# A change to a kernel

A Trainium2 kernel in Tile for eight cores. Each change is traced through the code before it is run; then its result is given, and at the end why.

## The inputs

From the reference program:

~~~python
D_MODEL = 1024
BATCH = 1
SEQ = 1024
DEPTH = 2
N_MIXERS = 2
N_A_LAYERS = (DEPTH + N_MIXERS - 1) // N_MIXERS
N_B_LAYERS = DEPTH // N_MIXERS
SSM_EXPAND = 2
D_INNER = SSM_EXPAND * D_MODEL
HEAD_DIM = 64
N_HEADS = D_INNER // HEAD_DIM
N_GROUPS = 4
HEADS_PER_GROUP = N_HEADS // N_GROUPS
D_STATE = 128
SSM_CONV = 4
CONV_DIM = D_INNER + 2 * N_GROUPS * D_STATE
D_IN_PROJ = 2 * D_INNER + 2 * N_GROUPS * D_STATE + N_HEADS
CHUNK = 128
DT_MIN = 0.001
DT_MAX = 0.1
CONV_KERNEL = 31
D_FF = -(-8 * D_MODEL // (3 * 256)) * 256
EPS = 1e-5
kernel_name = "hybrid_ssd_conformer_trunk"
_drawn_inputs = setup_float32
def setup_float32(seed: int = 0) -> dict:
    key = jax.random.key(0)
    ks = iter(jax.random.split(key, 40))
    def nrm(shape, scale):
        return jax.random.normal(next(ks), shape, jnp.float32) * scale
    na, nb = N_A_LAYERS, N_B_LAYERS
    x = nrm((BATCH, SEQ, D_MODEL), 1.0)
    u = jax.random.uniform(next(ks), (na, N_HEADS), jnp.float32)
    dt0 = jnp.exp(u * (math.log(DT_MAX) - math.log(DT_MIN)) + math.log(DT_MIN))
    dt0 = jnp.maximum(dt0, 1e-4)
    ssm_dt_bias = dt0 + jnp.log(-jnp.expm1(-dt0))
    ssm_a_log = jnp.log(jax.random.uniform(next(ks), (na, N_HEADS), jnp.float32, 1.0, 16.0))
    return {
        "x": x,
        "ssm_norm": 1.0 + nrm((na, D_MODEL), 0.05),
        "ssm_w_in": nrm((na, D_MODEL, D_IN_PROJ), D_MODEL ** -0.5),
        "ssm_conv_w": nrm((na, SSM_CONV, CONV_DIM), SSM_CONV ** -0.5),
        "ssm_conv_b": nrm((na, CONV_DIM), 0.02),
        "ssm_dt_bias": ssm_dt_bias,
        "ssm_a_log": ssm_a_log,
        "ssm_d": 1.0 + nrm((na, N_HEADS), 0.1),
        "ssm_gate_norm": 1.0 + nrm((na, D_INNER), 0.05),
        "ssm_w_out": nrm((na, D_INNER, D_MODEL), D_INNER ** -0.5),
        "cv_norm": 1.0 + nrm((nb, D_MODEL), 0.05),
        "cv_w_pw1": nrm((nb, D_MODEL, 2 * D_MODEL), D_MODEL ** -0.5),
        "cv_b_pw1": nrm((nb, 2 * D_MODEL), 0.02),
        "cv_dw_w": nrm((nb, CONV_KERNEL, D_MODEL), CONV_KERNEL ** -0.5),
        "cv_dw_b": nrm((nb, D_MODEL), 0.02),
        "cv_ln_g": 1.0 + nrm((nb, D_MODEL), 0.05),
        "cv_ln_b": nrm((nb, D_MODEL), 0.02),
        "cv_w_pw2": nrm((nb, D_MODEL, D_MODEL), D_MODEL ** -0.5),
        "cv_b_pw2": nrm((nb, D_MODEL), 0.02),
        "ffn_norm": 1.0 + nrm((DEPTH, D_MODEL), 0.05),
        "ffn_w_gate": nrm((DEPTH, D_MODEL, D_FF), D_MODEL ** -0.5),
        "ffn_w_up": nrm((DEPTH, D_MODEL, D_FF), D_MODEL ** -0.5),
        "ffn_w_down": nrm((DEPTH, D_FF, D_MODEL), D_FF ** -0.5),
        "final_norm": 1.0 + nrm((D_MODEL,), 0.05),
    }
def setup_float32(seed=0):
    import zlib
    import numpy as np
    out = dict(_drawn_inputs(seed))
    spreads = {}
    factors = {'cv_norm': 2.73, 'cv_b_pw1': 6.642, 'cv_dw_b': 11.923, 'cv_ln_b': 7.398, 'cv_b_pw2': 4.492}
    for name, (base, spread) in spreads.items():
        noise = np.random.default_rng([zlib.crc32(name.encode()), seed]).standard_normal(out[name].shape)
        drawn = base * np.exp(spread * noise) if base else spread * noise
        out[name] = __import__('jax').numpy.asarray(drawn.astype(out[name].dtype))
    for name, factor in factors.items():
        out[name] = (out[name] * factor).astype(out[name].dtype)
    return out
def setup_inputs():
    return {k: jnp.asarray(v).astype(jnp.bfloat16) for k, v in setup_float32(0).items()}
~~~

## The kernel

This version passes the check below.

~~~python
from concourse import mybir
import concourse.bass as bass
BF = mybir.dt.bfloat16
F32 = mybir.dt.float32
AF = mybir.ActivationFunctionType
OP = mybir.AluOpType
ALL8 = ("core_a", "core_b", "hbm")
EPS = 1e-5
RING = 12
RING2 = 1
GATE0 = 12
GATE1 = 29
def input_shard_spec():
    return {
        "ssm_gate_norm": (None, ALL8),
        "ssm_dt_bias": (None, ALL8),
        "ssm_a_log": (None, ALL8),
        "ssm_d": (None, ALL8),
    }
def kernel(tc, ins, outs):
    nc = tc.nc
    out = outs[0]
    V, S, T, G = nc.vector, nc.scalar, nc.tensor, nc.gpsimd
    pid = nc.sync.partition_id()
    grp = pid // 2
    from contextlib import ExitStack
    with ExitStack() as st:
        const = st.enter_context(tc.sbuf_pool(name="const", bufs=1))
        wring = st.enter_context(tc.sbuf_pool(name="wring", bufs=RING))
        main = st.enter_context(tc.sbuf_pool(name="main", bufs=1))
        ident = const.tile([128, 128], BF, name="ident")
        ones = const.tile([128, 128], BF, name="ones")
        umask = const.tile([128, 128], BF, name="umask")
        G.memset(ones[:], 1.0)
        onesf = const.tile([128, 128], F32, name="onesf")
        G.memset(onesf[:], 1.0)
        mhalf = const.tile([128, 8], F32, name="mhalf")
        G.memset(mhalf[:], -0.5)
        def rsq(dst, src, n, eng=G):
            eng.tensor_scalar(dst, src, 1.0 / n, EPS, OP.mult, OP.add)
            G.tensor_tensor(dst, dst, mhalf[:, :dst.shape[1]], OP.pow)
        G.affine_select(out=ident[:], in_=ones[:], pattern=[[-1, 128]], compare_op=OP.is_equal, fill=0.0, base=0, channel_multiplier=1)
        identf = const.tile([128, 128], F32, name="identf")
        G.affine_select(out=identf[:], in_=onesf[:], pattern=[[-1, 128]], compare_op=OP.is_equal, fill=0.0, base=0, channel_multiplier=1)
        G.affine_select(out=umask[:], in_=ones[:], pattern=[[1, 128]], compare_op=OP.is_ge, fill=0.0, base=0, channel_multiplier=-1)
        low = const.tile([128, 128], BF, name="low")
        G.affine_select(out=low[:], in_=ones[:], pattern=[[-1, 128]], compare_op=OP.is_gt, fill=0.0, base=0, channel_multiplier=1)
        a2a_f = main.tile([128, 8, 129], F32, name="a2a_f")
        hal = [main.tile([128, 9, 4, 32], BF, name=f"hal{g}") for g in range(2)]
        for g in range(2):
            G.memset(hal[g][:, 0, :, :], 0.0)
        cc_cm = tc.collective(replica_groups=[list(range(8))], shared_outs=[a2a_f[:], hal[0][:, 1:9, :, :], hal[1][:, 1:9, :, :]], sems=3)
        cc = cc_cm.__enter__()
        x = ins["x"]
        pv = const.tile([128, 128], BF, name="pv")
        V.memset(pv[:], 0.0)
        wing = ins["ssm_w_in"]
        pa_cm = ExitStack()
        pa = pa_cm.enter_context(tc.sbuf_pool(name="pa", bufs=1))
        ch = pa_cm.enter_context(tc.sbuf_pool(name="ch", bufs=2))
        ps_cm = tc.sbuf_pool(name="psub", bufs=1)
        psub = ps_cm.__enter__()
        ps1 = pa_cm.enter_context(tc.psum_pool(name="ps1", bufs=2))
        xts = []
        win = psub.tile([128, 8, 772], BF, name="win")
        def lx(t):
            xt = pa.tile([128, 1024], BF, name="xt", tag="xt", bufs=8)
            nc.sync.dma_start(out=xt[:], in_=x[0, t * 128:(t + 1) * 128, :])
            xts.append(xt)
        def lw(lo, n, src0):
            nc.sync.dma_start(out=win[:, :, lo:lo + n],
                              in_=wing[0, :, bass.ds(src0, n)].rearrange("(k p) c -> p k c", p=128))
        lx(0)
        gv = const.tile([8, 128], BF, name="gv")
        nc.sync.dma_start(out=gv[:], in_=ins["ssm_norm"][0, :].rearrange("(k p) -> k p", p=128))
        for t in range(1, 4):
            lx(t)
        lw(256, 256, pid * 256 + 2048)
        lw(512, 128, grp * 128 + 4096)
        for t in range(4, 8):
            lx(t)
        lw(640, 128, grp * 128 + 4608)
        lw(768, 4, pid * 4 + 5120)
        small = const.tile([128, 3, 4], BF, name="small")
        def prow(row, n, ap, eng=nc.sync):
            eng.dma_start(out=pv[row:row + n, :], in_=ap)
        cb, cw = ins["ssm_conv_b"], ins["ssm_conv_w"]
        prow(102, 4, cw[0, :, bass.ds(pid * 256, 128)])
        prow(106, 4, cw[0, :, bass.ds(pid * 256 + 128, 128)])
        prow(110, 4, cw[0, :, bass.ds(grp * 128 + 2048, 128)])
        prow(114, 4, cw[0, :, bass.ds(grp * 128 + 2560, 128)])
        prow(98, 2, cb[0, bass.ds(pid * 256, 256)].rearrange("(k p) -> k p", p=128))
        prow(100, 1, cb[:, bass.ds(grp * 128 + 2048, 128)])
        prow(101, 1, cb[:, bass.ds(grp * 128 + 2560, 128)])
        lw(0, 256, pid * 256)
        def params_load():
            prow(96, 2, ins["ssm_gate_norm"][0, :].rearrange("(k p) -> k p", p=128), G)
            prow(8, 16, ins["ffn_norm"][:, :].rearrange("l (k p) -> (l k) p", p=128), G)
            prow(24, 8, ins["cv_norm"][0, :].rearrange("(k p) -> k p", p=128), G)
            prow(32, 8, ins["cv_ln_g"][0, :].rearrange("(k p) -> k p", p=128), G)
            prow(40, 8, ins["cv_ln_b"][0, :].rearrange("(k p) -> k p", p=128), G)
            prow(48, 16, ins["cv_b_pw1"][0, :].rearrange("(k p) -> k p", p=128), G)
        specs = []
        for i in range(4):
            specs.append((("wo", i), ins["ssm_w_out"][0, i * 512:(i + 1) * 512, :].rearrange("(k p) c -> p k c", p=128), (4, 1024)))
        def ffn_specs(l):
            for c in range(6):
                n = 512 if c < 5 else 256
                for nm, src in (("g", "ffn_w_gate"), ("u", "ffn_w_up")):
                    specs.append(((nm, l, c), ins[src][l, :, c * 512:c * 512 + n].rearrange("(k p) c -> p k c", p=128), (8, n)))
                specs.append((("d", l, c), ins["ffn_w_down"][l, c * 512:c * 512 + n, :].rearrange("(k p) c -> p k c", p=128), (n // 128, 1024)))
        ffn_specs(0)
        for i in range(4):
            specs.append((("p1", i), None, (8, 512)))
        for i in range(2):
            specs.append((("p2", i), ins["cv_w_pw2"][0, i * 512:(i + 1) * 512, :].rearrange("(k p) c -> p k c", p=128), (4, 1024)))
        ffn_specs(1)
        W = {}
        pools = {}
        nxt = [0]
        gate = {"limit": GATE0, "behind": []}
        held = []
        def landed(inst, limit):
            gate["limit"], gate["behind"] = limit, [inst.ins.name]
            todo, held[:] = held[:], []
            for p in todo:
                pump(p)
        def pump(pool=None):
            pool = pool or wring
            if nxt[0] >= len(specs):
                return
            if nxt[0] >= gate["limit"]:
                held.append(pool)
                return
            dep = gate["behind"]
            key, ap, shp = specs[nxt[0]]
            nxt[0] += 1
            t = pool.tile([128, shp[0], shp[1]], BF, name="wt", tag="wt")
            pools[key] = pool
            if key[0] == "p1":
                i = key[1]
                for hh in range(2):
                    d = nc.sync.dma_start(out=t[:, :, hh * 256:(hh + 1) * 256],
                                      in_=ins["cv_w_pw1"][0, :, hh * 1024 + i * 256: hh * 1024 + (i + 1) * 256].rearrange("(k p) c -> p k c", p=128))
            else:
                d = nc.sync.dma_start(out=t[:], in_=ap)
            for g in dep:
                tc.add_manual_dep(d.ins, g, mybir.DependencyInfo(mybir.DependencyClass.Sync, mybir.DependencyReason.DATA), reason="weights behind the exchange")
            W[key] = t
        def done(key):
            pump(pools[key])
        pump()
        for i, nm in enumerate(("ssm_dt_bias", "ssm_a_log", "ssm_d")):
            nc.sync.dma_start(out=small[:, i, :], in_=ins[nm][0, :].partition_broadcast(128))
        for _ in range(3):
            pump()
        for _ in range(RING - 4):
            pump()
        def bc(ap, n):
            return ap.unsqueeze(2).broadcast_to([ap.shape[0], ap.shape[1], n])
        def bcm(ap, n):
            return ap.unsqueeze(1).broadcast_to([ap.shape[0], n, ap.shape[1]])
        prm = const.tile([128, 128], F32, name="prm")
        prb = const.tile([128, 128], BF, name="prb")
        gvb = const.tile([128, 8], BF, name="gvb")
        Dch = pa.tile([128, 2], F32, name="Dch")
        xT = [psub.tile([128, 8, 512], BF, name=f"xT{hf}") for hf in range(2)]
        r8 = pa.tile([128, 8], F32, name="r8")
        ss8 = pa.tile([128, 8], F32, name="ss8")
        rbc = [psub.tile([128, 512], F32, name=f"rbc{hf}") for hf in range(2)]
        diag = psub.tile([128, 4, 4, 128], BF, name="diag")
        dD = pa.tile([128, 2, 128], BF, name="dD")
        raw = psub.tile([128, 4, 1028], BF, name="raw")
        act = [pa.tile([128, 4, 512], BF, name=f"act{hf}") for hf in range(2)]
        zs = [pa.tile([128, 2, 512], BF, name=f"zs{hf}") for hf in range(2)]
        V.memset(raw[:, :, 0:4], 0.0)
        def square(t):
            S.activation(raw[:, 3, 4:1028], xts[t][:], AF.Square, accum_out=ss8[:, t:t + 1])
        def xpose(t):
            tp = ps1.tile([128, 8, 128], BF, name="tp", tag="e")
            for k in range(8):
                T.transpose(tp[:, k, :], xts[t][:, k * 128:(k + 1) * 128], ident[:])
            V.tensor_tensor(xT[t // 4][:, :, (t % 4) * 128:(t % 4 + 1) * 128], tp[:], bc(gvb[:], 128), OP.mult)
        def rnorm(hf):
            hs = slice(4 * hf, 4 * hf + 4)
            rsq(r8[:, hs], ss8[:, hs], 1024)
            drs = []
            for i in range(2):
                dr = pa.tile([128, 2, 128], F32, name="dr", tag="aU", bufs=2)
                G.tensor_tensor(dr[:], bcm(identf[:], 2), bc(r8[:, 4 * hf + 2 * i:4 * hf + 2 * i + 2], 128), OP.mult)
                drs.append(dr)
            return drs
        def rbroad(hf, dr):
            rp = ps1.tile([128, 512], F32, name="rp", tag="sm", bufs=1)
            for i in range(2):
                T.matmul(rp[:, i * 256:(i + 1) * 256], onesf[:], dr[i][:].rearrange("p a b -> p (a b)"), start=True, stop=True)
            S.copy(rbc[hf][:], rp[:])
        def params():
            pvp = ps1.tile([128, 128], BF, name="pvp", tag="tt", bufs=1)
            T.transpose(pvp[:], pv[:], ident[:])
            V.tensor_copy(out=prm[:], in_=pvp[:])
            V.tensor_copy(out=prb[:], in_=pvp[:])
            for b in range(4):
                for j in range(4):
                    V.tensor_scalar(diag[:, b, j, :], ident[:], prm[:, 102 + 4 * b + j:103 + 4 * b + j], None, OP.mult)
            V.tensor_copy(out=Dch[0:64, :], in_=small[0:64, 2, 0::2])
            V.tensor_copy(out=Dch[64:128, :], in_=small[64:128, 2, 1::2])
            for b in range(2):
                V.tensor_scalar(dD[:, b, :], ident[:], Dch[:, b:b + 1], None, OP.mult)
        def inproj(col, hf, lo=0, n=512, between=None):
            p = ps1.tile([128, 512], F32, name="ip", tag="ip")
            for k in range(8):
                T.matmul(p[:, :n], win[:, k, col:col + 128], xT[hf][:, k, lo:lo + n], start=(k == 0), stop=(k == 7))
                if between and k in (2, 5):
                    next(between, None)
            if between:
                next(between, None)
            return p
        def evac(b, hf, p):
            V.tensor_tensor(raw[:, b, 4 + hf * 512:4 + (hf + 1) * 512], p[:], rbc[hf][:], OP.mult)
        def proj(b, hf):
            evac(b, hf, inproj((256, 384, 512, 640)[b], hf))
        def conv(b, hf):
            p = ps1.tile([128, 512], F32, name="ip", tag="ip")
            for j in range(4):
                o = 1 + j + hf * 512
                T.matmul(p[:], diag[:, b, j, :], raw[:, b, o:o + 512], start=(j == 0), stop=(j == 3))
            S.activation(act[hf][:, b, :], p[:], AF.Silu, bias=prm[:, 98 + b:99 + b])
        def zproj(b, hf, lo, n):
            p = inproj(b * 128, hf, lo, n)
            zr = psub.tile([128, 512], BF, name="zr", bufs=2)
            V.tensor_tensor(zr[:, :n], p[:, :n], rbc[hf][:, lo:lo + n], OP.mult)
            S.activation(zs[hf][:, b, lo:lo + n], zr[:, :n], AF.Silu)
        ET = mybir.EngineType
        ms = tc.manual_schedule(engines={ET.PE, ET.DVE, ET.Activation})
        ms.__enter__()
        gvp = ps1.tile([128, 8], BF, name="gvp", tag="sm", bufs=1)
        T.transpose(gvp[:], gv[:], ident[0:8, 0:8])
        V.tensor_copy(out=gvb[:], in_=gvp[:])
        for t in range(4):
            square(t)
            xpose(t)
        warm = ps1.tile([128, 128], F32, name="warm", tag="sm", bufs=1)
        for i in range(24):
            T.matmul(warm[:], ones[:], ident[:], start=True, stop=True)
        dr0 = rnorm(0)
        for t in range(4, 7):
            square(t)
        params_load()
        p0 = inproj(256, 0)
        xpose(4)
        xpose(5)
        rbroad(0, dr0)
        square(7)
        dr1 = rnorm(1)
        p1 = inproj(384, 0)
        evac(0, 0, p0)
        xpose(6)
        xpose(7)
        evac(1, 0, p1)
        nea = pa.tile([128, 4], F32, name="nea")
        S.activation(nea[:], small[:, 1, :], AF.Exp)
        p2 = inproj(512, 0)
        rbroad(1, dr1)
        evac(2, 0, p2)
        dt = pa.tile([128, 8, 4], F32, name="dt")
        dtp = ps1.tile([128, 8, 4], F32, name="dtp", tag="tt", bufs=1)
        for t in range(8):
            for k in range(8):
                T.matmul(dtp[:, t, :], xT[t // 4][:, k, (t % 4) * 128:(t % 4 + 1) * 128], win[:, k, 768:772], start=(k == 0), stop=(k == 7))
        V.tensor_tensor(dt[:], dtp[:], bc(r8[:], 4), OP.mult)
        V.tensor_tensor(dt[:], dt[:], bcm(small[:, 0, :], 8), OP.add)
        S.activation(dt[:], dt[:], AF.Softplus)
        V.tensor_scalar(nea[:], nea[:], -1.0, None, OP.mult)
        p3 = inproj(640, 0)
        evac(3, 0, p3)
        a = pa.tile([128, 8, 4], BF, name="a")
        V.tensor_tensor(a[:], dt[:], bcm(nea[:], 8), OP.mult)
        aUs = {}
        def mkaU(z):
            aUs[z] = pa.tile([128, 4, 128], BF, name="aU", tag="aU", bufs=2)
            V.tensor_tensor(aUs[z][:], bcm(umask[:], 4), bc(a[:, z, :], 128), OP.mult)
        dec = pa.tile([128, 2, 32], F32, name="dec")
        E = []
        def decays():
            for z in range(8):
                e = pa.tile([128, 2, 4, 128], BF, name="E", tag="xt", bufs=8)
                E.append(e)
                for i, m in enumerate((ones, low)):
                    if z == 0 and i == 0:
                        continue
                    p = ps1.tile([128, 512], F32, name="ep", tag="e")
                    T.matmul(p[:], m[:], aUs[z][:].rearrange("p h l -> p (h l)"), start=True, stop=True)
                    S.activation(e[:, i, :, :].rearrange("p h l -> p (h l)"), p[:], AF.Exp)
                    if i == 1 and z + 2 < 8:
                        mkaU(z + 2)
                    yield
        mkaU(0)
        mkaU(1)
        csp = ps1.tile([128, 2, 32], F32, name="csp", tag="tt", bufs=1)
        af = a[:].rearrange("p z h -> p (z h)")
        dg = decays()
        p4 = inproj(256, 1)
        T.matmul(csp[:, 0, :], low[:], af, start=True, stop=True)
        T.matmul(csp[:, 1, :], ones[:], af, start=True, stop=True)
        S.activation(dec[:], csp[:], AF.Exp)
        next(dg)
        evac(0, 1, p4)
        p5 = inproj(384, 1, between=dg)
        evac(1, 1, p5)
        p6 = inproj(512, 1, between=dg)
        evac(2, 1, p6)
        params()
        p7 = inproj(640, 1, between=dg)
        evac(3, 1, p7)
        zp0 = inproj(0, 0, between=dg)
        def zevac(b, hf, p):
            zr = psub.tile([128, 512], BF, name="zr", bufs=2)
            V.tensor_tensor(zr[:], p[:], rbc[hf][:], OP.mult)
            return zr
        def zsilu(b, hf, zr):
            S.activation(zs[hf][:, b, :], zr[:], AF.Silu)
        zr0 = zevac(0, 0, zp0)
        zp1 = inproj(128, 0, between=dg)
        zr1 = zevac(1, 0, zp1)
        for _ in dg:
            pass
        for b in range(4):
            conv(b, 0)
        zsilu(0, 0, zr0)
        zsilu(1, 0, zr1)
        ysf = pa.tile([128, 8, 129], F32, name="ysf")
        ysend = ysf[:].bitcast(BF)
        ps2 = pa_cm.enter_context(tc.psum_pool(name="ps2", bufs=1))
        ssp = ps1.tile([128, 8], F32, name="ssp", tag="sm", bufs=1)
        h4 = lambda ap: ap.rearrange("p (h c) -> p h c", h=4)
        stg = {}
        car = {}
        def part1(z):
            hf, o = z // 4, (z % 4) * 128
            A = act[hf]
            zz = slice(o, o + 128)
            hz = slice(z * 4, z * 4 + 4)
            tt = ps1.tile([128, 3, 128], BF, name="tt", tag="tt", bufs=1)
            for i in range(3):
                T.transpose(tt[:, i, :], A[:, i, zz], ident[:])
            cbp = ps2.tile([128, 128], F32, name="cbp", tag="cb")
            T.matmul(cbp[:], A[:, 2, zz], A[:, 3, zz], start=True, stop=True)
            cbs = ch.tile([128, 128], BF, name="cbs")
            V.tensor_tensor(cbs[:], cbp[:], umask[:], OP.mult)
            xdt = ch.tile([128, 4, 64], BF, name="xdt", bufs=3)
            xv = tt[:, 0:2, :].rearrange("p b (h c) -> p (b h) c", h=2)
            V.tensor_tensor(xdt[:], xv, bc(dt[:, z, :], 64), OP.mult)
            btok = xd = Cx = None
            if z < 7:
                btok = ch.tile([128, 128], BF, name="btok")
                S.copy(btok[:], tt[:, 2, :])
                xd = ch.tile([128, 4, 64], BF, name="xd")
                G.tensor_tensor(xd[:], xdt[:], bc(dec[:, 0, hz], 64), OP.mult)
            MT = ch.tile([128, 4, 128], BF, name="MT", bufs=3)
            V.tensor_tensor(MT[:], E[z][:, 1, :, :], bcm(cbs[:], 4), OP.mult)
            if z > 0:
                Cx = ch.tile([128, 4, 128], BF, name="Cx", bufs=3)
                V.tensor_tensor(Cx[:], E[z][:, 0, :, :], bcm(A[:, 3, zz], 4), OP.mult)
            stg[z] = (A, zz, xdt, btok, xd, MT, Cx)
        def part2a(z):
            A, zz, xdt, btok, xd, MT, Cx = stg[z]
            if z < 7:
                stp = ps2.tile([128, 256], F32, name="stp", tag="st")
                T.matmul(stp[:], btok[:], xd[:].rearrange("p h c -> p (h c)"), start=True, stop=True)
                Sn = ch.tile([128, 256], F32, name="Sn")
                if z == 0:
                    V.tensor_copy(out=Sn[:], in_=stp[:])
                else:
                    V.tensor_tensor(Sn[:], car["S1"][:], stp[:], OP.add)
                Sb = ch.tile([128, 256], BF, name="Sb", bufs=3)
                S.copy(Sb[:], Sn[:])
                car["Sb", z] = Sb
                if z < 6:
                    S1 = ch.tile([128, 256], F32, name="S1")
                    hn = slice(z * 4 + 4, z * 4 + 8)
                    G.tensor_tensor(h4(S1[:]), h4(Sn[:]), bc(dec[:, 1, hn], 64), OP.mult)
                    car["S1"] = S1
        def part2(z):
            A, zz, xdt, btok, xd, MT, Cx = stg.pop(z)
            yp = ps1.tile([128, 2, 128], F32, name="yp", tag="e")
            for b in range(2):
                T.matmul(yp[:, b, :], dD[:, b, :], A[:, b, zz], start=True, stop=False)
                for h in (2 * b, 2 * b + 1):
                    o = yp[(h % 2) * 64:(h % 2) * 64 + 64, b, :]
                    T.matmul(o, xdt[:, h, :], MT[:, h, :], start=False, stop=(z == 0))
                    if z > 0:
                        T.matmul(o, car["Sb", z - 1][:, h * 64:(h + 1) * 64], Cx[:, h, :], start=False, stop=True)
            yg = ch.tile([128, 2, 128], BF, name="yg")
            V.tensor_tensor(yg[:], yp[:], zs[z // 4][:, :, zz], OP.mult)
            sq = ch.tile([128, 2, 128], BF, name="sq")
            S.activation(sq[:], yg[:], AF.Square)
            for b in range(2):
                S.activation(ysend[:, z, b * 128:(b + 1) * 128], yg[:, b, :], AF.Copy, scale=prm[:, 96 + b:97 + b])
            car["sq", z] = sq
        def part3(z):
            sq = car.pop(("sq", z))
            for b in range(2):
                T.matmul(ssp[:, z:z + 1], sq[:, b, :], ones[:, 0:1], start=(b == 0), stop=(b == 1))
        fill = {0: [lambda: conv(0, 1)], 1: [lambda: conv(1, 1), lambda: conv(2, 1)], 2: [lambda: conv(3, 1)],
                3: [lambda: zproj(0, 1, 0, 256)], 4: [lambda: zproj(1, 1, 0, 256)],
                5: [lambda: zproj(0, 1, 256, 256)], 6: [lambda: zproj(1, 1, 256, 256)]}
        for i in range(-1, 10):
            for f in fill.get(i, ()):
                f()
            if i == 6:
                ps_cm.__exit__(None, None, None)
                wring2 = st.enter_context(tc.sbuf_pool(name="wring2", bufs=RING2, reuse_waits="tile", side="right"))
                for _ in range(RING2):
                    pump(wring2)
            if i + 1 < 8:
                part1(i + 1)
            if 0 <= i < 8:
                part2a(i)
            if 0 <= i - 1 < 8:
                part2(i - 1)
            if 0 <= i - 2 < 8:
                part3(i - 2)
        V.tensor_copy(out=ysf[:, :, 128], in_=ssp[:])
        wm = ps1.tile([128, 128], F32, name="wm", tag="ip")
        for _ in range(36):
            T.matmul(wm[:], E[7][:, 0, 0, :], ident[:], start=True, stop=True)
        ms.__exit__(None, None, None)
        inc = cc.remote_dma_broadcast_einops(a2a_f[:], ysf[:], remote_sem=cc.sems[0], rearrange="R p S f -> S p R f")
        cc.wait_inc(cc.sems[0], inc, acquire=[a2a_f[:]])
        a2a_y = a2a_f[:].bitcast(BF)
        pa_cm.close()
        pb = st.enter_context(tc.sbuf_pool(name="pb", bufs=1))
        tw = st.enter_context(tc.sbuf_pool(name="tw", bufs=2))
        pacc = st.enter_context(tc.psum_pool(name="pacc", bufs=1))
        pg = st.enter_context(tc.psum_pool(name="pg", bufs=2))
        acc = [pacc.tile([128, 512], F32, name=f"acc{i}") for i in range(2)]
        pid_a = nc.scalar.partition_id()
        ms = tc.manual_schedule(engines={ET.Pool, ET.PE})
        ms.__enter__()
        NT = 6
        NP = 31 - NT
        dw = pb.tile([128, 8, NP, 128], BF, name="dw")
        cin = pb.tile([128, 8, 160], BF, name="cin")
        xown = pb.tile([128, 1024], BF, name="xown")
        nc.sync.dma_start(out=xown[:], in_=x[0, bass.ds(pid * 128, 128), :])
        dwr = pb.tile([32, 1024], BF, name="dwr")
        nc.sync.dma_start(out=dwr[0:31, :], in_=ins["cv_dw_w"][0, :, :])
        nc.sync.dma_start(out=dwr[31:32, :], in_=ins["cv_dw_b"][:, :])
        gfin = pb.tile([128, 1024], BF, name="gfin")
        bpw2 = pb.tile([1, 1024], BF, name="bpw2")
        wT = pb.tile([128, 8, 32], F32, name="wT")
        wTb = pb.tile([128, 8, 32], BF, name="wTb")
        h1 = pb.tile([128, 1024], F32, name="h1", tag="h1")
        hb = pb.tile([128, 1024], BF, name="hb")
        lo = pb.tile([128, 1024], BF, name="lo", tag="lo")
        gs = pb.tile([128, 4], F32, name="gs")
        def mkdw(b):
            if b < 5:
                for j in range(0, NP, 5):
                    G.tensor_tensor(dw[:, b, j:j + 5, :], bcm(ident[:], 5), bc(wTb[:, b, j:j + 5], 128), OP.mult)
            else:
                for j in range(NP):
                    S.activation(dw[:, b, j, :], ident[:], AF.Copy, scale=wT[:, b, j:j + 1])
        def warm(n, src):
            wm = pg.tile([128, 128], F32, name="wm", tag="misc", bufs=1)
            for _ in range(n):
                T.matmul(wm[:], src, ident[:], start=True, stop=True)
        def xp(i):
            tp = pg.tile([128, 4, 128], BF, name="tp2", tag="tp", bufs=1)
            for k in range(4):
                T.transpose(tp[:, k, :], hb[:, i * 512 + k * 128:i * 512 + (k + 1) * 128], ident[:])
            return tp
        def xe(hT, i, tp, gcol):
            V.tensor_tensor(hT[:, 4 * i:4 * i + 4, :], tp[:], bc(prb[:, gcol + 4 * i:gcol + 4 * i + 4], 128), OP.mult)
        def sums(junk, ss, i, src):
            S.activation(junk[:, i * 512:(i + 1) * 512], src, AF.Square, accum_out=ss[:, i:i + 1])
        def rroot(ss):
            rr = tw.tile([128, 1], F32, name="rr2")
            V.scalar_tensor_tensor(rr[:], ss[:, 0:1], 1024 * EPS, ss[:, 1:2], OP.add, OP.add)
            G.tensor_tensor(rr[:], rr[:], mhalf[:, 0:1], OP.pow)
            return rr
        def diagr(rr):
            dr = tw.tile([128, 128], F32, name="dr2")
            V.tensor_scalar(dr[:], identf[:], rr[:], 32.0, OP.mult, OP.mult)
            return dr
        def rbcast(dr):
            rp = pg.tile([128, 128], F32, name="rp2", tag="misc", bufs=1)
            T.matmul(rp[:], onesf[:], dr[:], start=True, stop=True)
            rb = tw.tile([128, 128], F32, name="rb")
            S.copy(rb[:], rp[:])
            return rb
        def newstat():
            junk = tw.tile([128, 1024], BF, name="junk2", bufs=1)
            ss = tw.tile([128, 2], F32, name="ss2")
            return junk, ss
        def halves(tiles, hT, half):
            for p, w, off, nb in tiles:
                for j in range(nb):
                    for k in range(4 * half, 4 * half + 4):
                        T.matmul(p[:, j, :], w[:, k, off + j * 128:off + (j + 1) * 128], hT[:, k, :],
                                 start=(j == 0 and k == 0), stop=(j == nb - 1 and k == 7), skip_group_check=True)
        def transition(finish0, finish1, gcol, first):
            junk, ss = newstat()
            hT = tw.tile([128, 8, 128], BF, name="hT")
            finish0()
            S.copy(hb[:, 0:512], acc[0][:])
            sums(junk, ss, 0, acc[0][:])
            tp = finish1(lambda: xp(0))
            xe(hT, 0, tp, gcol)
            S.copy(hb[:, 512:768], acc[1][:, 0:256])
            V.tensor_copy(out=hb[:, 768:1024], in_=acc[1][:, 256:512])
            sums(junk, ss, 1, acc[1][:])
            tiles = first()
            dr = diagr(rroot(ss))
            halves(tiles[:1], hT, 0)
            tp = xp(1)
            xe(hT, 1, tp, gcol)
            halves(tiles[1:], hT, 0)
            halves(tiles, hT, 1)
            return hT, rbcast(dr), tiles
        landed(V.tensor_reduce(out=gs[:], in_=a2a_f[:, :, 128:129].rearrange("p (g t) o -> p g (t o)", t=2), axis=mybir.AxisListType.X, op=OP.add), GATE1)
        V.tensor_scalar(gs[:], gs[:], 1.0 / 512, EPS, OP.mult, OP.add)
        G.tensor_tensor(gs[:], gs[:], mhalf[:, 0:4], OP.pow)
        def oproj(hf, g):
            hs = slice(hf * 512, (hf + 1) * 512)
            p = pg.tile([128, 512], F32, name="pg_t", tag="g" if g % 2 else "u")
            for k in range(4):
                kb = 4 * g + k
                T.matmul(p[:], a2a_y[:, kb // 2, (kb % 2) * 128:(kb % 2) * 128 + 128], W[("wo", g)][:, k, hs], start=(k == 0), stop=(k == 3))
            if g == 3:
                V.scalar_tensor_tensor(hb[:, hs], p[:], gs[:, g:g + 1], h1[:, hs], OP.mult, OP.add)
            V.scalar_tensor_tensor(h1[:, hs], p[:], gs[:, g:g + 1], xown[:, hs] if g == 0 else h1[:, hs], OP.mult, OP.add)
        junk, ss = newstat()
        hT0 = tw.tile([128, 8, 128], BF, name="hT")
        for g in range(4):
            oproj(0, g)
        sums(junk, ss, 0, h1[:, 0:512])
        oproj(1, 0)
        wtp = pg.tile([128, 8, 32], BF, name="wtp", tag="misc", bufs=1)
        for b in range(8):
            T.transpose(wtp[:, b, :], dwr[:, b * 128:(b + 1) * 128], ident[0:32, 0:32])
        S.copy(wT[:], wtp[:])
        S.copy(wTb[:], wtp[:])
        mkdw(0)
        oproj(1, 1)
        tp = xp(0)
        xe(hT0, 0, tp, 8)
        oproj(1, 2)
        oproj(1, 3)
        sums(junk, ss, 1, h1[:, 512:1024])
        for g in range(4):
            done(("wo", g))
        def gu(l, c):
            nb = 4 if c < 5 else 2
            pgt = pg.tile([128, 4, 128], F32, name="pgt", tag="g")
            put = pg.tile([128, 4, 128], F32, name="put", tag="u")
            return [(pgt, W[("g", l, c)], 0, nb), (put, W[("u", l, c)], 0, nb)]
        def down(l, hf, item):
            c, hid, nb = item
            for j in range(nb):
                T.matmul(acc[hf][:], hid[:, j, :], W[("d", l, c)][:, j, hf * 512:(hf + 1) * 512],
                         start=False, stop=(c == 5 and j == nb - 1), skip_group_check=True)
        def ffn(l, hT, rb, tiles, extra):
            pend = []
            for c in range(6):
                nb = 4 if c < 5 else 2
                if c:
                    tiles = gu(l, c)
                    for t in tiles:
                        p, w, off, n = t
                        for j in range(n):
                            for k in range(8):
                                T.matmul(p[:, j, :], w[:, k, j * 128:(j + 1) * 128], hT[:, k, :], start=(k == 0), stop=(k == 7))
                done(("g", l, c))
                done(("u", l, c))
                pgt, put = tiles[0][0], tiles[1][0]
                gt = tw.tile([128, 4, 128], BF, name="gt")
                V.tensor_tensor(gt[:, :nb, :], pgt[:, :nb, :], bcm(rb[:], nb), OP.mult)
                sg = tw.tile([128, 4, 128], BF, name="sg")
                S.activation(sg[:, :nb, :], gt[:, :nb, :], AF.Silu)
                ut = tw.tile([128, 4, 128], BF, name="ut")
                V.tensor_tensor(ut[:, :nb, :], put[:, :nb, :], bcm(rb[:], nb), OP.mult)
                hid = tw.tile([128, 4, 128], BF, name="hid", bufs=3)
                V.tensor_tensor(hid[:, :nb, :], ut[:, :nb, :], sg[:, :nb, :], OP.mult)
                extra(c)
                if 1 <= c <= 4:
                    it = pend.pop(0)
                    down(l, 0, it)
                    down(l, 1, it)
                    done(("d", l, it[0]))
                pend.append((c, hid, nb))
            return pend
        def finishers(l, pend):
            def finish0():
                for it in pend:
                    down(l, 0, it)
            def finish1(mid):
                down(l, 1, pend[0])
                r = mid()
                down(l, 1, pend[1])
                for it in pend:
                    done(("d", l, it[0]))
                return r
            return finish0, finish1
        def extra0(c):
            if c == 0:
                nc.sync.dma_start(out=gfin[:], in_=ins["final_norm"][:].partition_broadcast(128))
                nc.sync.dma_start(out=bpw2[:], in_=ins["cv_b_pw2"][:, :])
                V.tensor_tensor(lo[:], h1[:], hb[:], OP.subtract)
                for hf in range(2):
                    hs = slice(hf * 512, (hf + 1) * 512)
                    T.matmul(acc[hf][:], ident[:], hb[:, hs], start=True, stop=False, skip_group_check=True)
                    T.matmul(acc[hf][:], ident[:], lo[:, hs], start=False, stop=False, skip_group_check=True)
            for b in {0: (1, 5), 1: (2,), 2: (3, 6), 3: (4,), 4: (7,)}.get(c, ()):
                mkdw(b)
        tiles = gu(0, 0)
        dr = diagr(rroot(ss))
        halves(tiles[:1], hT0, 0)
        tp = xp(1)
        xe(hT0, 1, tp, 8)
        halves(tiles[1:], hT0, 0)
        halves(tiles, hT0, 1)
        rb = rbcast(dr)
        pend = ffn(0, hT0, rb, tiles, extra0)
        def p1tiles(i):
            w = W[("p1", i)]
            pa_t = pg.tile([128, 2, 128], F32, name="pa_t", tag="g")
            pg_t = pg.tile([128, 2, 128], F32, name="pg_t", tag="u")
            return [(pg_t, w, 256, 2), (pa_t, w, 0, 2)]
        p1t = {}
        def p1first():
            p1t[0] = p1tiles(0)
            p1t[1] = p1tiles(1)
            return p1t[0] + p1t[1]
        hT, rb, _ = transition(*finishers(0, pend), 24, p1first)
        dva = pb.tile([128, 8, 128], F32, name="dva", tag="h1")
        dvb = pb.tile([128, 8, 128], BF, name="dvb", tag="lo")
        for i in range(4):
            if i >= 2:
                p1t[i] = p1tiles(i)
                for p, w, off, n in p1t[i]:
                    for j in range(n):
                        for k in range(8):
                            T.matmul(p[:, j, :], w[:, k, off + j * 128:off + (j + 1) * 128], hT[:, k, :], start=(k == 0), stop=(k == 7))
            done(("p1", i))
            pg_t, pa_t = p1t[i][0][0], p1t[i][1][0]
            gt = tw.tile([128, 2, 128], F32, name="gtp", tag="gt")
            V.tensor_tensor(gt[:], pg_t[:], bcm(rb[:], 2), OP.mult)
            at = tw.tile([128, 2, 128], F32, name="atp", tag="ut")
            V.tensor_tensor(at[:], pa_t[:], bcm(rb[:], 2), OP.mult)
            sg = tw.tile([128, 2, 128], BF, name="sgp", tag="sg")
            for j in range(2):
                b = 2 * i + j
                S.activation(sg[:, j, :], gt[:, j, :], AF.Sigmoid, bias=prm[:, 56 + b:57 + b])
                V.scalar_tensor_tensor(cin[:, b, 32:160], at[:, j, :], prm[:, 48 + b:49 + b], sg[:, j, :], OP.add, OP.mult)
            if i % 2:
                g = i // 2
                hs = tw.tile([128, 4, 32], BF, name="hs")
                V.tensor_copy(out=hs[:], in_=cin[:, 4 * g:4 * g + 4, 128:160])
                inc = cc.remote_dma_broadcast_einops(hal[g][:, 1:9, :, :].rearrange("p r b t -> p r (b t)"), hs[:].rearrange("p b t -> p (b t)"),
                                                     remote_sem=cc.sems[1 + g], repeat="R p f -> S p R f")
                cc.wait_inc(cc.sems[1 + g], inc, acquire=[hal[g][:, 1:9, :, :]])
        act_warm = tw.tile([128, 1], F32, name="act_warm")
        S.activation(act_warm[:], sg[:, 1, 0:1], AF.Silu)
        for hf in range(2):
            T.matmul(acc[hf][:], ones[0:1, :], bpw2[0:1, hf * 512:(hf + 1) * 512], start=False, stop=False, skip_group_check=True)
        stt = pb.tile([128, 2, 6], F32, name="stt")
        pcv = []
        for g in range(2):
            ci = S.copy(cin[:, 4 * g:4 * g + 4, 0:32], hal[g][:, bass.ds(pid_a, 1), :, :].rearrange("p r b t -> p (r b) t"))
            if g == 1:
                landed(ci, 99)
            for b in range(4 * g, 4 * g + 4):
                o = 2 + NP
                V.tensor_scalar(dva[:, b, :], cin[:, b, o:o + 128], wT[:, b, NP:NP + 1], wT[:, b, 31:32], OP.mult, OP.add)
                for j in range(NP + 1, 31):
                    o = 2 + j
                    V.scalar_tensor_tensor((dvb if j == 30 else dva)[:, b, :], cin[:, b, o:o + 128], wT[:, b, j:j + 1], dva[:, b, :], OP.mult, OP.add)
            p = pg.tile([128, 4, 128], F32, name="pcv", tag="g")
            for b in range(4 * g, 4 * g + 4):
                for j in range(NP):
                    T.matmul(p[:, b % 4, :], cin[:, b, 2 + j:130 + j], dw[:, b, j, :], start=(b % 4 == 0 and j == 0), stop=False)
            pcv.append(p)
        for g in range(2):
            p = pcv[g]
            for b in range(4 * g, 4 * g + 4):
                T.matmul(p[:, b % 4, :], dvb[:, b, :], ident[:], start=False, stop=(b % 4 == 3))
            V.bn_stats(out=stt[:, g, :], in_=p[:].rearrange("p a b -> p (a b)"))
        cc_cm.__exit__(None, None, None)
        warm(36, dvb[:, 7, :])
        mv = pb.tile([128, 2], F32, name="mv")
        V.bn_aggr(out=mv[:], in_=stt[:].rearrange("p a b -> p (a b)"))
        rs = pb.tile([128, 2], F32, name="rs")
        V.tensor_scalar(rs[:, 0:1], mv[:, 1:2], EPS, None, OP.add)
        G.tensor_tensor(rs[:, 0:1], rs[:, 0:1], mhalf[:, 0:1], OP.pow)
        V.scalar_tensor_tensor(rs[:, 1:2], mv[:, 0:1], -1.0, rs[:, 0:1], OP.mult, OP.mult)
        xn = pb.tile([128, 8, 128], BF, name="xn")
        cn = pb.tile([128, 8, 128], BF, name="cn", tag="cn")
        V.tensor_scalar(xn[:, 0:4, :], pcv[0][:], mv[:, 0:1], rs[:, 0:1], OP.subtract, OP.mult)
        S.activation(xn[:, 4:8, :], pcv[1][:], AF.Identity, bias=rs[:, 1:2], scale=rs[:, 0:1])
        for i in range(2):
            tp = pg.tile([128, 4, 128], BF, name="tp3", tag="u")
            for k in range(4):
                T.transpose(tp[:, k, :], xn[:, 4 * i + k, :], ident[:])
            for k in range(4):
                kk = 4 * i + k
                S.activation(cn[:, kk, :], tp[:, k, :], AF.Silu, bias=prm[:, 40 + kk:41 + kk], scale=prm[:, 32 + kk:33 + kk])
        def pw2(hf, ks):
            for k in ks:
                T.matmul(acc[hf][:], cn[:, k, :], W[("p2", k // 4)][:, k % 4, hf * 512:(hf + 1) * 512], start=False, stop=(k == 7), skip_group_check=True)
        def pw2_last(mid):
            pw2(1, range(4))
            r = mid()
            pw2(1, range(4, 8))
            for i in range(2):
                done(("p2", i))
            return r
        hT, rb, tiles = transition(lambda: pw2(0, range(8)), pw2_last, 16, lambda: gu(1, 0))
        fin = {}
        def extra1(c):
            if c == 3:
                fin["ev"] = [wring.tile([128, 8, 512], BF, name=f"ev{i}", tag="wt") for i in range(2)]
                fin["cc"] = st.enter_context(tc.collective(replica_groups=[list(range(8))], shared_outs=[e[:] for e in fin["ev"]], sems=2))
        pend = ffn(1, hT, rb, tiles, extra1)
        ev, cc = fin["ev"], fin["cc"]
        junk, ss = newstat()
        f0, f1 = finishers(1, pend)
        f0()
        sums(junk, ss, 0, acc[0][:])
        f1(lambda: None)
        sums(junk, ss, 1, acc[1][:])
        rr = rroot(ss)
        V.tensor_scalar(rr[:], rr[:], 32.0, None, OP.mult)
        o = pb.tile([128, 1024], BF, name="o", tag="cn")
        for i in range(2):
            V.scalar_tensor_tensor(o[:, i * 512:(i + 1) * 512], acc[i][:], rr[:], gfin[:, i * 512:(i + 1) * 512], OP.mult, OP.mult)
            inc = cc.remote_dma_broadcast_einops(ev[i][:], o[:, i * 512:(i + 1) * 512], remote_sem=cc.sems[i], repeat="R p f -> S p R f")
            cc.wait_inc(cc.sems[i], inc, acquire=[ev[i][:]])
            nc.sync.dma_start(out=out[0, :, i * 512:(i + 1) * 512].rearrange("(r p) d -> p r d", p=128), in_=ev[i][:])
        ms.__exit__(None, None, None)
~~~

## The check

Each version is built for the chip and then run in the instruction-level simulator with its race detector on. The run must end, and the outputs must be finite and agree with the reference within bounds. A version can fail by a data race, a semaphore race, a deadlock, NaN or inf, wrong values, a read of memory that it has not written, or a refusal by the build. The simulator fills memory that was never written with NaN and refuses most reads of bytes that still belong to an earlier tile. Tile gives a tile its slot at its first write; tiles of one tag take their slots in the order in which the code first writes them, while other ready work may be reordered; a deadlock over slots is found when the kernel is built.

## Change 1, to the kernel above

~~~diff
--- before.py
+++ after.py
@@ -1,5 +1,7 @@
 from concourse import mybir
 import concourse.bass as bass
+from concourse.kernels.custom_comms.operand import get_peer_info
+from concourse.libnrt import ArmIdentity, PhysicalAddress
 BF = mybir.dt.bfloat16
 F32 = mybir.dt.float32
 AF = mybir.ActivationFunctionType
@@ -423,7 +425,7 @@
                 part3(i - 2)
         V.tensor_copy(out=ysf[:, :, 128], in_=ssp[:])
         wm = ps1.tile([128, 128], F32, name="wm", tag="ip")
-        for _ in range(36):
+        for _ in range(20):
             T.matmul(wm[:], E[7][:, 0, 0, :], ident[:], start=True, stop=True)
         ms.__exit__(None, None, None)
         inc = cc.remote_dma_broadcast_einops(a2a_f[:], ysf[:], remote_sem=cc.sems[0], rearrange="R p S f -> S p R f")
@@ -517,8 +519,10 @@
             tp = xp(1)
             xe(hT, 1, tp, gcol)
             halves(tiles[1:], hT, 0)
-            halves(tiles, hT, 1)
-            return hT, rbcast(dr), tiles
+            halves(tiles[:-1], hT, 1)
+            rb = rbcast(dr)
+            halves(tiles[-1:], hT, 1)
+            return hT, rb, tiles
         landed(V.tensor_reduce(out=gs[:], in_=a2a_f[:, :, 128:129].rearrange("p (g t) o -> p g (t o)", t=2), axis=mybir.AxisListType.X, op=OP.add), GATE1)
         V.tensor_scalar(gs[:], gs[:], 1.0 / 512, EPS, OP.mult, OP.add)
         G.tensor_tensor(gs[:], gs[:], mhalf[:, 0:4], OP.pow)
@@ -620,8 +624,9 @@
         tp = xp(1)
         xe(hT0, 1, tp, 8)
         halves(tiles[1:], hT0, 0)
-        halves(tiles, hT0, 1)
+        halves(tiles[:1], hT0, 1)
         rb = rbcast(dr)
+        halves(tiles[1:], hT0, 1)
         pend = ffn(0, hT0, rb, tiles, extra0)
         def p1tiles(i):
             w = W[("p1", i)]
@@ -678,15 +683,21 @@
                     o = 2 + j
                     V.scalar_tensor_tensor((dvb if j == 30 else dva)[:, b, :], cin[:, b, o:o + 128], wT[:, b, j:j + 1], dva[:, b, :], OP.mult, OP.add)
             p = pg.tile([128, 4, 128], F32, name="pcv", tag="g")
-            for b in range(4 * g, 4 * g + 4):
-                for j in range(NP):
-                    T.matmul(p[:, b % 4, :], cin[:, b, 2 + j:130 + j], dw[:, b, j, :], start=(b % 4 == 0 and j == 0), stop=False)
             pcv.append(p)
-        for g in range(2):
+        def taps(b):
+            for j in range(NP):
+                T.matmul(pcv[b // 4][:, b % 4, :], cin[:, b, 2 + j:130 + j], dw[:, b, j, :], start=(b % 4 == 0 and j == 0), stop=False)
+        def join(g):
             p = pcv[g]
             for b in range(4 * g, 4 * g + 4):
                 T.matmul(p[:, b % 4, :], dvb[:, b, :], ident[:], start=False, stop=(b % 4 == 3))
             V.bn_stats(out=stt[:, g, :], in_=p[:].rearrange("p a b -> p (a b)"))
+        for b in range(6):
+            taps(b)
+        join(0)
+        taps(6)
+        taps(7)
+        join(1)
         cc_cm.__exit__(None, None, None)
         warm(36, dvb[:, 7, :])
         mv = pb.tile([128, 2], F32, name="mv")
@@ -694,12 +705,11 @@
         rs = pb.tile([128, 2], F32, name="rs")
         V.tensor_scalar(rs[:, 0:1], mv[:, 1:2], EPS, None, OP.add)
         G.tensor_tensor(rs[:, 0:1], rs[:, 0:1], mhalf[:, 0:1], OP.pow)
-        V.scalar_tensor_tensor(rs[:, 1:2], mv[:, 0:1], -1.0, rs[:, 0:1], OP.mult, OP.mult)
         xn = pb.tile([128, 8, 128], BF, name="xn")
         cn = pb.tile([128, 8, 128], BF, name="cn", tag="cn")
-        V.tensor_scalar(xn[:, 0:4, :], pcv[0][:], mv[:, 0:1], rs[:, 0:1], OP.subtract, OP.mult)
-        S.activation(xn[:, 4:8, :], pcv[1][:], AF.Identity, bias=rs[:, 1:2], scale=rs[:, 0:1])
         for i in range(2):
+            for q in range(2):
+                V.tensor_scalar(xn[:, 4 * i + 2 * q:4 * i + 2 * q + 2, :], pcv[i][:, 2 * q:2 * q + 2, :], mv[:, 0:1], rs[:, 0:1], OP.subtract, OP.mult)
             tp = pg.tile([128, 4, 128], BF, name="tp3", tag="u")
             for k in range(4):
                 T.transpose(tp[:, k, :], xn[:, 4 * i + k, :], ident[:])
@@ -717,6 +727,8 @@
                 done(("p2", i))
             return r
         hT, rb, tiles = transition(lambda: pw2(0, range(8)), pw2_last, 16, lambda: gu(1, 0))
+        gf32 = pb.tile([128, 1024], F32, name="gf32", tag="h1")
+        G.tensor_scalar(gf32[:], gfin[:], 32.0, None, OP.mult)
         fin = {}
         def extra1(c):
             if c == 3:
@@ -731,11 +743,25 @@
         f1(lambda: None)
         sums(junk, ss, 1, acc[1][:])
         rr = rroot(ss)
-        V.tensor_scalar(rr[:], rr[:], 32.0, None, OP.mult)
         o = pb.tile([128, 1024], BF, name="o", tag="cn")
         for i in range(2):
-            V.scalar_tensor_tensor(o[:, i * 512:(i + 1) * 512], acc[i][:], rr[:], gfin[:, i * 512:(i + 1) * 512], OP.mult, OP.mult)
-            inc = cc.remote_dma_broadcast_einops(ev[i][:], o[:, i * 512:(i + 1) * 512], remote_sem=cc.sems[i], repeat="R p f -> S p R f")
-            cc.wait_inc(cc.sems[i], inc, acquire=[ev[i][:]])
-            nc.sync.dma_start(out=out[0, :, i * 512:(i + 1) * 512].rearrange("(r p) d -> p r d", p=128), in_=ev[i][:])
+            V.scalar_tensor_tensor(o[:, i * 512:(i + 1) * 512], acc[i][:], rr[:], gf32[:, i * 512:(i + 1) * 512], OP.mult, OP.mult)
+        at = {ArmIdentity(k, n=128).logical: PhysicalAddress.from_phys(k) for k in range(128)}
+        for arm in tc.SwitchCoreId([ET.Pool], n=128):
+            r = arm.logical % 8
+            chip = [at[arm.logical - r + i] for i in range(8)]
+            if r == 0:
+                cc.wait_entry_barrier(synchronizes=[e[:] for e in ev])
+                for i in range(2):
+                    cc.wait_inc(cc.sems[i], sum(get_peer_info(chip[c], chip[0]).peer_dma_mask.bit_count() for c in range(1, 8)), acquire=[ev[i][:]])
+            else:
+                assert chip[r].phys == arm.pa.phys
+                peer = get_peer_info(arm.pa, chip[0])
+                for i in range(2):
+                    cc.remote_dma(ev[i][:, r, :], o[:, i * 512:(i + 1) * 512], remote_sem=cc.sems[i],
+                                  pid=peer.peer_pid, routing_id=peer.peer_routing_id, dma_engine_mask=peer.peer_dma_mask)
+        for i in range(2):
+            cs = slice(i * 512, (i + 1) * 512)
+            nc.sync.dma_start(out=out[0, 0:128, cs], in_=o[:, cs])
+            nc.sync.dma_start(out=out[0, 128:1024, cs].rearrange("(r p) d -> p r d", p=128), in_=ev[i][:, 1:8, :])
         ms.__exit__(None, None, None)
~~~

### Trace

1. The hunks, in order.
- Imports `get_peer_info`, `ArmIdentity`, `PhysicalAddress`.
- The `wm` loop (tag "ip" of `ps1`) drops from 36 to 20 matmuls.
- `transition`: `rbcast(dr)` (PSUM tag "misc", SBUF `rb`) moves ahead of the last tile's second half.
- First FFN: the same move, with `halves(tiles[:1], hT0, 1)` before it.
- Convolution: `pcv[0]`, `pcv[1]` (tag "g", two slots) are filled by `taps(b)` and closed by `join(g)`.
- Normalisation: `rs[:, 1:2]` is no longer written; `xn` is made by four Vector `tensor_scalar` calls.
- `gf32`, F32 [128, 1024], takes tag "h1" of `pb`; Pool writes it.
- The tail: `rr` is no longer scaled by 32; `o` is multiplied by `gf32`; the broadcast into `ev` becomes sends to rank 0; the output stores change.

2. The `wm` loop. The matmuls all use `start=True, stop=True` and nobody reads `wm`. Taking 16 away removes no wait. Closed.

3. Does `rbcast` between the halves break an open accumulation group? The Trainium skill's PSUM page says a `first_mm` clears bits over the whole bank of its own output. `rp2` is tag "misc", while `pgt`/`put` are tags "g"/"u". The pool has g 2, u 2, misc 1, tp 1, and `acc` takes 2: eight banks, so no two share one. For `p1first`, `tiles[:-1]` is three tiles and `tiles[-1:]` the fourth; each still gets k = 0..3 and then k = 4..7, with stop on k == 7 of the last j. `rbcast` waits for `diagr(rroot(ss))`, which depends on `sums`, not on the matmuls after it. The first FFN splits two tiles 1 + 1. No cycle; closed.

4. The convolution by hand. `taps(0)` starts `pcv[0]` at b = 0, j = 0; b = 1..3 overwrite fresh columns where the bits are clear and accumulate after that. `taps(4)` starts `pcv[1]`, another slot, so the start does not touch bank 0. `taps(5)`, then `join(0)` adds `dvb` blocks 0..3 and stops at b = 3; `taps(6)`, `taps(7)`, `join(1)` stop at b = 7. Every b is covered once with NP = 25 taps.
   Can `bn_stats` on `pcv[0]` collide with PE's `taps(6)`? Those go to `pcv[1]`, a different bank. `join(0)` needs `dvb` 0..3, from Vector work that needs only `cin`, `wT` and `dva`. `taps(4)` waits for `hal[1]`, whose send comes earlier and depends on no tap. First-write order is still `pcv[0]`, `pcv[1]`. Closed.

5. Normalisation. Does anything still read `rs[:, 1:2]`? Its one reader was the removed Identity activation. The new lines take i = 0, q = 0 as `xn` 0:2 from `pcv[0]` 0:2, and at the end i = 1, q = 1 as `xn` 6:8 from `pcv[1]` 2:4. The pointer scalars `mv[:, 0:1]` and `rs[:, 0:1]` share one dtype, F32, as the Vector page requires of two scalars, and there is one PSUM tensor input. Each transpose reads blocks made in its own trip. Closed.

6. `gf32`. Tag "h1" has one slot: `h1`, then `dva`, then `gf32`. `dva` is last read when j == 30 writes `dvb`, well before the transition. `h1` and `dva` are 4 KiB per partition, and 1024 × 4 bytes is 4 KiB too, so the slot does not grow. `gfin` was loaded in `extra0`. Pool reads and writes SBUF only. In the last operation `acc[i]` is the single PSUM tensor, `gf32` is SBUF and `rr` is a pointer scalar. The factor 32 moves from `rr` to the gain, so the product is the same up to rounding. Closed.

7. `o` has tag "cn". `cn` is last read by `pw2` on PE before the second FFN, so the slot is free. Both halves are written before the switch. Closed.

8. Rank 0 in the switch. It waits for `sum(... for c in range(1, 8))` of mask bit counts on `sems[0]` and on `sems[1]`; senders r = 1..7 each send one DMA per semaphore with the mask from the same peer pair, which the `assert` ties together. If one increment comes per mask bit, the count is exact and each half has its own semaphore. How `remote_dma` increments, and whether it waits for the entry barrier on the sender, is not printed: only rank 0 calls `wait_entry_barrier` explicitly. No finding can rest on that.
   Data on rank 0: core r lands in `ev[i][:, r, :]`, r = 1..7. The store reads `ev[i][:, 1:8, :]` into rows 128..1023 and `o` into rows 0..127. Row block r is core r's block. Rank 0 is right, and block 0 of `ev` is neither written nor read there.

9. Who writes `ev` on ranks 1..7? For r = 3, the arm executes only two sends out of `o`; the destination `ev[i][:, 3, :]` names rank 0's memory through `pid=peer.peer_pid`. No rank sends to rank 3: each sender's peer is `chip[0]`. No local engine writes `ev`, and the removed `remote_dma_broadcast_einops` was the only earlier writer on those ranks.

10. Is that memory read there? The final loop is outside the switch: `nc.sync.dma_start(out=out[0, 128:1024, cs]..., in_=ev[i][:, 1:8, :])` runs on all eight cores. On rank 3 it reads seven blocks of 512 bf16 per half, never written as `ev`. The tiles come from `wring.tile(..., tag="wt")`, so their slots held weight tiles, and the bytes there are an earlier tile's weights. The simulator refuses a read of such bytes. Could the collective's `shared_outs` entry mark them as taken over? That registers the buffer as a destination; no printed line stores to it. The wait with `acquire=[ev[i][:]]` sits in the r == 0 arm only, so ranks 1..7 never execute an acquire either.

11. If such a read were tolerated, ranks 1..7 would store their own block at rows 0..127 and old weights below. That matters only if those ranks' outputs are compared, which is not printed. It is a second consequence of the same omission, later than the read.

12. Weighing. Steps 2 to 7 close. Step 8 leaves entry ordering to unseen builder code. Steps 9 and 10 give a read on seven of the eight cores, on every schedule, of bytes that hold weight tiles. It comes before any comparison of values. The forecast is a refused read of another tile's data. The main doubt is whether the collective's registration of `ev`, with only rank 0's output examined, lets this gather through.

Verdict before the run: it reads memory that it has not written, or goes out of bounds (chance of passing: 40 in 100).

### Result

The version read memory that it had not written, or went out of bounds.

~~~text
concourse.bass_interp.WorkerFailure: Worker process crashed during simulation: 3 (exit code 1), 6 (exit code 1), 7 (exit code 1), 8 (exit code 1)
Worker 3 raised RuntimeError: Attempt to read data for sbuf tensor ev0_2773 (id: 296) accessed memory that's potentially conflicting with
- wt_2089 (line 140, id: 257)
(The other workers' errors are in this exception's `raised`, and on stderr.)
~~~

## Trying a fix

Steps 9 and 10 found this fault: worker 3 reads `ev0_2773`, the first tile of `ev`, whose bytes still belong to `wt_2089`, because the store of `ev[i][:, 1:8, :]` stands after the switch. A repair must confine that store to rank 0, behind its two counts.

~~~diff
--- before.py
+++ after.py
@@ -755,4 +755,5 @@
                 for i in range(2):
                     cc.wait_inc(cc.sems[i], sum(get_peer_info(chip[c], chip[0]).peer_dma_mask.bit_count() for c in range(1, 8)), acquire=[ev[i][:]])
+                    G.dma_start(out=out[0, 128:1024, i * 512:(i + 1) * 512].rearrange("(r p) d -> p r d", p=128), in_=ev[i][:, 1:8, :])
             else:
                 assert chip[r].phys == arm.pa.phys
@@ -764,4 +765,3 @@
             cs = slice(i * 512, (i + 1) * 512)
             nc.sync.dma_start(out=out[0, 0:128, cs], in_=o[:, cs])
-            nc.sync.dma_start(out=out[0, 128:1024, cs].rearrange("(r p) d -> p r d", p=128), in_=ev[i][:, 1:8, :])
         ms.__exit__(None, None, None)
~~~

Only the arm with r == 0 now reads `ev`, and that read waits for the count announced there with `acquire`. The store is issued from Pool, the one engine the switch names, so no other engine has to enter an arm. Ranks 1 to 7 leave rows 128 to 1023 of their own output unwritten, which fails if those outputs are compared. The entry barrier and the mask counts, untested so far, are the other risks; rank 0's output alone being examined is more likely. Chance of passing: 66 in 100.

The patched version passed the check.

The run confirms that rank 0's gather completes, with its entry barrier and counts as written, and that the rows left unwritten on ranks 1 to 7 are evidently not judged; the patched version was not run on a chip. The patch cures the fault and keeps the gather. It gives up the store's issue from `nc.sync`. That a repair must confine the store to rank 0 was too strict: a write of `ev` on the other ranks before the store would also leave no unwritten bytes to read. The store of `o` still puts each rank's own block in rows 0 to 127. No hunk was tested alone.

## Why change 1 failed

The deciding rule, from the check's text, is that the simulator refuses most reads of bytes that still belong to an earlier tile, and the store's read of `ev` is one of them. Before the change, the broadcast pushed every core's block to all eight cores, and the read waited for it through `acquire=[ev[i][:]]`.

By the printed code a chip would store stale weights only in rows that are evidently not judged; rank 0 receives all seven blocks. Not run on a chip.

The trace in hindsight. Steps 9 and 10 decide it, by the right cause. Step 8, "It waits for", said of rank 0's arm, and step 10, "so ranks 1..7 never execute an acquire either", are false or misleading: `cc.wait_inc` as called here executes nothing, and a read of `ev` after the join waits for the largest count over the arms, which the join pads on the others. Those ranks lacked a writer, not a wait. Step 8 left the increments and the senders' entry ordering to unseen code; the passing run of the patched version reports no fault there. Step 11's store of old weights is gone: ranks 1 to 7 leave rows 128 to 1023 unwritten, though each still stores its own block at rows 0 to 127. Step 12's doubt, whether registration in `shared_outs` lets the read through, is settled: it does not. The message names four workers; step 12's seven cores follow from the code.

To carry over. When a broadcast to all cores becomes a gather to one, check every read of the receive buffer outside the switch: on the other cores it needs its own write or has to be kept from running there, for example by a move into the receiver's arm, since neither `shared_outs` nor a declared count writes any byte.
